# A change to a kernel

A Trainium2 kernel in raw Bass. Each change is traced through the code before it is run; then its result is given, and at the end why.

## The inputs

From the reference program:

~~~python
D_MODEL = 1024
BATCH = 1
SEQ = 512
DEPTH = 1
D_MIX = D_MODEL
CONV_CH = D_MIX // 2
CONV_WIDTH = 31
FOX_HEADS = 8
FOX_HEAD_DIM = 64
FOX_WIDTH = FOX_HEADS * FOX_HEAD_DIM
Q_BLOCK = 128
N_MEM = 256
MEM_HEADS = 4
MEM_HEAD_DIM = 128
MEM_INNER = MEM_HEADS * MEM_HEAD_DIM
D_FF = 4 * D_MODEL
EPS = 1e-6
NEG_INF = -1e30
IN_COLS = 2 * CONV_CH + 3 * FOX_WIDTH + FOX_HEADS
DEPTH_2 = 2
N_MIXERS = 2
N_MLA_LAYERS = (DEPTH_2 + 1) // N_MIXERS
N_HYENA_LAYERS = DEPTH_2 // N_MIXERS
MLA_HEADS = 8
QK_NOPE_DIM = 128
QK_ROPE_DIM = 64
V_HEAD_DIM = 128
Q_LORA_RANK = 384
KV_LORA_RANK = 256
MLA_IN_DIM = Q_LORA_RANK + KV_LORA_RANK + QK_ROPE_DIM
ROPE_THETA = 10000.0
HYENA_ORDER = 2
HYENA_EMB_DIM = 33
HYENA_FILTER_WIDTH = 64
HYENA_FAST_DECAY = 0.3
HYENA_SLOW_DECAY = 1.5
HYENA_TARGET = 1e-2
SHORT_CONV_WIDTH = 3
D_FF_2 = 2816
FFN_CONV_WIDTH = 3
NORM_EPS = 1e-5
RMS_EPS = 1e-6
DEEPNORM_ALPHA = (2.0 * DEPTH_2) ** 0.25
DEEPNORM_BETA = (8.0 * DEPTH_2) ** -0.25
def setup_inputs(seed=0):
    out = dict(first_inputs(seed))
    for name, value in second_inputs(seed + 1).items():
        if name != "x":
            out[name + "_2"] = value
    return out
def setup_inputs(seed=0):
    import zlib
    import numpy as np
    out = dict(_drawn_inputs(seed))
    spreads = {}
    factors = {'mla_g_q_2': 8.0,
     'mla_g_kv_2': 8.0,
     'hy_freq_2': 4.566,
     'hy_d_bias_2': 4.884,
     'ln1_b_2': 2.675}
    for name, (base, spread) in spreads.items():
        noise = np.random.default_rng([zlib.crc32(name.encode()), seed]).standard_normal(out[name].shape)
        drawn = base * np.exp(spread * noise) if base else spread * noise
        out[name] = __import__('jax').numpy.asarray(drawn.astype(out[name].dtype))
    for name, factor in factors.items():
        out[name] = (out[name] * factor).astype(out[name].dtype)
    return out
~~~

## The kernel

This version passes the check below. Parts that the changes do not touch are left out, as marked.

~~~python
from contextlib import ExitStack
import numpy as np
import concourse.bass as bass
from concourse import mybir
F = mybir.dt.float32
R = mybir.dt.float32r
I32 = mybir.dt.int32
ALU = mybir.AluOpType
ACT = mybir.ActivationFunctionType
AX = mybir.AxisListType.X
S = 512
D = 1024
# ... lines 13 to 77 left out
UNITS = [(sgn, o, c, rb) for o in range(2) for sgn in range(2) for c in range(2) for rb in range(2)]
class Quiet:
    def then_inc(self, sem, n):
        return self
QUIET = Quiet()
class Values:
# ... lines 84 to 87 left out
    def up(self, sem, *names, by=1):
        n = self.count[id(sem)] = self.count.get(id(sem), 0) + by
        for name in names:
            self.value[name] = (sem, n)
        return sem, by
    def now(self, sem):
        return sem, self.count.get(id(sem), 0)
    def at(self, *name):
        if not self.final:
            return None, 0
        return self.value[name]
class Lane:
    def __init__(self, eng):
        self.eng, self.passed = eng, {}
    def wait_ge(self, sem, value):
        if self.eng is None or self.passed.get(id(sem), 0) >= value:
            return
        self.eng.wait_ge(sem, value)
        self.passed[id(sem)] = value
    def mm(self, out, lhs, rhs, start, stop, shared=False):
        if self.eng is None:
            return QUIET
        if shared:
            return self.eng.matmul(out, lhs, rhs, start=start, stop=stop, skip_group_check=True)
        return self.eng.matmul(out, lhs, rhs, start=start, stop=stop)
    def mm3(self, out, lh, ll, rh, rl, start, stop, shared=False):
        self.mm(out, ll, rh, start, False, shared)
        self.mm(out, lh, rl, False, False, shared)
        return self.mm(out, lh, rh, False, stop, shared)
# ... lines 117 to 126 left out
    def copy(self, out, src, scale=1.0):
        return self.act(out, src, ACT.Copy, scale)
# ... lines 129 to 140 left out
    def low(self, out, src, high):
        return self.tt(out, src, high.bitcast(F), ALU.subtract)
# ... lines 143 to 158 left out
        self.n, self.order, self.slot, self.before = n, [], {}, {}
# ... lines 160 to 162 left out
        self.before[name] = self.order[k - self.n] if k >= self.n else None
# ... lines 164 to 208 left out
def build(nc, t):
    es = ExitStack()
    BASE = 16512
    def sb(name, kb, shape, dt=F):
        return nc.alloc_sbuf_tensor_at(name, shape, dt, offset=BASE + int(kb * 1024))
    def sem(name):
        return es.enter_context(nc.semaphore(name))
    with es:
        psum = [es.enter_context(nc.psum_tensor(f"ps{i}", [128, 512], F)) for i in range(8)]
        acc, act_tile, dve_tile, pool_tile = sem("acc"), sem("act_tile"), sem("dve_tile"), sem("pool_tile")
# ... lines 219 to 229 left out
        V = Values()
        up, at, now = V.up, V.at, V.now
# ... lines 232 to 239 left out
        IDT = sb("IDT", 75, [128, 128])
        ONE = sb("ONE", 75.5, [128, 128])
        IDR = sb("IDR", 76, [128, 128], R)
        MKR = sb("MKR", 76.5, [128, 128], R)
        SWAP = sb("SWAP", 76.5, [128, 128])
        SM = sb("SM", 77, [128, 256])
        TMP = [sb(f"TMP{i}", 78 + 2 * i, [128, 512]) for i in range(6)]
# ... lines 247 to 258 stand in the diff
        FH = sb("FH", A + 116.25, [128, 64], R)
        FL = sb("FL", A + 116.5, [128, 64], R)
        E0 = [TMP[4][0:1, :], TMP[5][0:1, :]]
        EB = sb("EB", 34, [16, 128])
        KD, XD = t["kd"], t["xd"]
        HH = sb("HH", A, [128, 8, 512], R)
        HL = sb("HL", A + 16, [128, 8, 512], R)
# ... lines 266 to 312 left out
        CQH = sb("CQH", A + 32, [128, 3, 512], R)
        CQL = sb("CQL", A + 38, [128, 3, 512], R)
        CVH = sb("CVH", A + 44, [128, 2, 512], R)
        CVL = sb("CVL", A + 48, [128, 2, 512], R)
# ... lines 317 to 349 left out
        def par(name, i=0, p=slice(0, 128)):
# ... lines 351 to 354 left out
        def bank(*group):
            return psum[bank_of[group]]
        def sums_of(nb, *group):
            return bank(*group)[:, 0:SUMW * nb:SUMW]
        def tmp(*name):
            return TMP[ring.slot[name]]
        def blk(i):
            return slice(128 * i, 128 * i + 128)
        def turning(o, j):
            return TMP[4 + j % 2] if o else tmp("zt", 0, j)
        def rows(o, m):
            return 2 + (CH["dft_z"][0] + m) % 2 if o and m < 2 else m % 2
        def half(c):
            return slice(512 * c, 512 * c + 512)
        def tokens(c):
            return slice(0, 512) if c is None else slice(256 * c, 256 * c + 256)
        def piece(c):
            return (0,) if c == 0 else ()
        def gated_here(o, m):
# ... lines 374 to 379 stand in the diff
            c = 128 if i == 1 else 0
            return bank("fs", h, max(i, 1))[:, c:c + 128 * (i + 1)]
        def turned(j):
            return slice((0, 512, 896)[j], (512, 896, 1280)[j])
        def tensor_program(pe):
            turn, held, tenant, begun = [0], set(), [None] * 8, set()
            def open_bank(*group, hold=False):
# ... lines 387 to 412 left out
            def column_sum(parts, nb=4, first=0):
                for group, ap, need, freed, done in parts:
                    ps = bank(*group) if group in begun else open_bank(*group, hold=True)
                    pe.wait_ge(*at(*need))
                    for b in range(nb):
                        ins = pe.mm(ps[:, SUMW * b:SUMW * b + SUMW], ap[:, blk(first + b)], ONE[:, 0:SUMW],
# ... lines 419 to 429 left out
            def spread(*group, slot, nb=4):
                ps = open_bank(*group)
                pe.wait_ge(*at("col", *group))
                for b in range(nb):
                    ins = pe.mm(ps[:, blk(b)], SM[:, slot + b:slot + b + 1].to_broadcast([128, 128]), IDT[:],
                                b == 0, b == nb - 1, shared=True)
                ins.then_inc(*up(acc, group))
            def keep_busy(products, n, *spent):
                wh, _ = place(n)
                pe.wait_ge(*at("w_high", n))
                for _ in range(products):
                    pe.mm(bank(*spent)[:], IDR[:], wh[:, 0:512], True, True, shared=True)
            def total(*group, ap, need, hold=False):
                ps = open_bank(*group, hold=hold)
                pe.wait_ge(*at(*need))
                pe.mm(ps[:], ONE[:], ap, True, True).then_inc(*up(acc, group))
            def gemm(group, chunks, KT, MT, operand, need, after=None, between=None, base=0, head=True, within=None,
                     halves=None, tail=None):
                def step(ps, m, k, wh, wl, h=None, *sub):
# ... lines 449 to 452 left out
                    return pe.mm3(ps[:, p], wh[:, col:col + 128], wl[:, col:col + 128], rh[:, p], rl[:, p],
# ... lines 454 to 509 left out
            for l in range(3):
                for c in range(2):
                    p = slice(256 * c, 256 * c + 256)
                    ps = open_bank("mlp", l, c)
                    pe.wait_ge(*at("f1"))
                    if l == 0:
                        pe.wait_ge(*at("zf"))
                        lhs, rhs = SM[0:33, 0:64], TMP[1][0:33, p]
                    else:
                        pe.wait_ge(*at("sin", l - 1, c))
                        lhs, rhs = SM[0:64, 64 * l:64 * l + 64], TMP[0 if l == 1 else 3][0:64, p]
                    pe.mm(ps[0:64, 0:256], lhs, rhs, True, True).then_inc(*up(acc, ("mlp", l, c)))
            def make_h(sgn, o, c, rb):
# ... lines 523 to 532 stand in the diff
                    for m in range(nm):
                        ps = open_bank("sp", o, kind, m, c)
                        for kt in range(2):
                            col = kt * 128 * nm + 128 * m + 1024 * part
                            q = 2 * (part ^ (m // 2)) + kt
                            pe.wait_ge(*at("hp", part, o, q, c))
                            ins = pe.mm3(ps[:], wh[:, col:col + 128], wl[:, col:col + 128], HPH[:, part, q, half(c)],
                                         HPL[:, part, q, half(c)], kt == 0, kt == 1)
                        last = [("w_used", n)] * (m == nm - 1 and c == 1 and o == 1 and kind != "c")
                        ins.then_inc(*up(acc, ("sp", o, kind, m, c), *last))
                        if between and m < 2:
                            between(c, m)
            for c in range(2):
                for rb in range(2):
                    make_h(0, 0, c, rb)
            spectrum(0, 0, "c", 0, 4, lambda c, rb: make_h(1, 0, c, rb))
            spectrum(1, 0, "x", 0, 1)
            spectrum(0, 0, "s", 1, 4, lambda c, rb: make_h(0, 1, c, rb))
            spectrum(0, 1, "c", 0, 4, lambda c, rb: make_h(1, 1, c, rb))
# ... lines 552 to 558 left out
            for k in range(8):
                pe.wait_ge(*at("hn", 0, k))
                ins = pe.mm3(ps[0:8, :], FH[:, 8 * k:8 * k + 8], FL[:, 8 * k:8 * k + 8], *feat(k), k == 0, k == 7)
# ... lines 562 to 564 left out
            def turn_f(n):
                if n == 0:
                    ps = open_bank("ft_")
                    pe.wait_ge(*at("fs_"))
                    for b in range(4):
                        ins = pe.turn(ps[:, 8 * b:8 * b + 8], FZ[:, blk(b)], IDT[0:8, 0:8])
# ... lines 571 to 581 left out
            for k in range(4):
                ins = pe.mm(ps[0:8, 128 * k:512], SM[:, 128 + 8 * k:136 + 8 * k], DG[:, 0:512 - 128 * k], k == 0, k == 3)
# ... lines 584 to 586 left out
            for c, n in enumerate(CH["win_v"]):
                wh, wl = chunk(n)
                for b in range(4):
                    for k in range(4):
                        kk = 4 * c + k
                        ins = pe.mm3(vb[b][:], HH[:, kk, blk(b)], HL[:, kk, blk(b)], wh[:, 512 * k:512 * k + 512],
# ... lines 593 to 598 left out
            def qk_tile(n):
# ... lines 600 to 603 left out
                for k in range(8):
                    col = (2 * k + n % 2) * 128
                    ins = pe.mm3(ps[:], wh[:, col:col + 128], wl[:, col:col + 128], *feat(k), k == 0, k == 7)
                ins.then_inc(*up(acc, ("qk", n), *[("w_used", CH["win_qk"][n // 2])] * (n % 2)))
            def fox_s(h):
                pb, j, ab, g = 64 * (h % 2), h // 2, 32 * (h % 4), h // 4
                hd = slice(pb, pb + 64)
                for i in (0, 2, 3):
                    open_bank("fs", h, max(i, 1))
                for i in range(4):
                    nk = 128 * (i + 1)
                    pe.mm(logits(h, i)[:, nk - 128:nk], IDR[:], MKR[:], i != 1, False, True)
                for q in range(4):
                    pe.wait_ge(*at("aug", q, g))
                for i in range(4):
                    pe.mm(logits(h, i), QA[ab:ab + 4, g, blk(i)], KA[ab:ab + 4, g, 0:128 * (i + 1)], False, False, True)
                pe.wait_ge(*at("q", j))
                pe.wait_ge(*at("k", j))
                for i in range(4):
                    nk = 128 * (i + 1)
                    ins = pe.mm3(logits(h, i), QH[hd, j, blk(i)], QL[hd, j, blk(i)], KH[hd, j, 0:nk], KL[hd, j, 0:nk],
# ... lines 625 to 637 left out
            def fox_pv(h):
                ps = open_bank("fo", h)
                for j in range(4):
                    q = slice(TOFS[j] + 128 * j, TOFS[j] + 512)
                    pe.wait_ge(*at("pt", h, min(j, 2)))
                    pe.wait_ge(*at("vv", j))
                    ins = pe.mm3(ps[:, 128 * j:512], VH[:, j, blk(h // 2)], VL[:, j, blk(h // 2)], PTH[:, q], PTL[:, q],
                                 j == 0, j == 3, shared=True)
                ins.then_inc(*up(acc, ("fo", h)))
            def mem_k(c, *tiles):
# ... lines 648 to 650 left out
                for k in range(8):
                    pe.wait_ge(*at("hm", k))
                    for m in tiles:
                        col = (2 * k + m) * 128
                        ins = pe.mm3(ps[m][:, 0:256], wh[:, col:col + 128], wl[:, col:col + 128], HMH[k],
# ... lines 656 to 686 left out
            def post(s, name):
                reserve("yp", s)
                close("yp", s)
                first = (("ys", s), DG, ("yacc", s, 5), None)
                last = (("ys", s), tmp(name, 7), ("ysq", s, 7), (name, 7))
                column_sum([(("ys", s), tmp(name, 6), ("ysq", s, 6), (name, 6), None),
                            (*(last if s == 3 else first), None), (*(first if s == 3 else last), ("ys", s))])
# ... lines 694 to 697 left out
            def mem_v(c, b):
                n = CH["w_mv"][c]
                wh, wl = chunk(n)
                for k in range(4):
                    kk = 4 * c + k
                    ins = pe.mm3(vb[b][:], HMH[kk][:, blk(b)], HML[:, kk, blk(b)], wh[:, 512 * k:512 * k + 512],
# ... lines 704 to 711 left out
            def mem_q(n):
# ... lines 713 to 715 left out
                for k in range(8):
                    col = (2 * k + n % 2) * 128
                    pe.wait_ge(*at("hn", 1, k))
                    ins = pe.mm3(ps[:], wh[:, col:col + 128], wl[:, col:col + 128], *feat(k), k == 0, k == 7)
                ins.then_inc(*up(acc, ("mq", n), *[("w_used", w)] * (n % 2)))
            def mem_s(h):
                for i in range(4):
# ... lines 723 to 727 left out
                    ins = pe.mm3(ps[:, c:c + 256], QMH[:, h, blk(i)], QML[:, h, blk(i)], KMH[:, h, :], KML[:, h, :],
# ... lines 729 to 805 left out
            def swap(*group, src, need):
# ... lines 807 to 809 left out
                pe.mm(ps[:], SWAP[:], src, True, True).then_inc(*up(acc, group))
# ... lines 811 to 856 left out
            def mla_s(h):
                p, hh = h // 2, h % 2
                for i in range(4):
# ... lines 860 to 862 left out
                    pe.mm3(ps[:], QNH[:, hh, blk(i)], QNL[:, hh, blk(i)], KNH[:, hh, :], KNL[:, hh, :], True, False)
                    pe.wait_ge(*at("qr", p, hh))
                    pe.wait_ge(*at("kr"))
                    pe.mm(ps[:], QR[hh][:, blk(i)], KRL[:], False, False)
                    pe.mm(ps[:], QR[hh][:, blk(i)], KRH[:], False, True).then_inc(*up(acc, ("ls", h, i)))
            def mla_t(h):
                for j in range(4):
                    ps = open_bank("lt", h, j)
                    for i in range(4):
                        pe.wait_ge(*at("lp", h, i))
                        ins = pe.turn(ps[:, blk(i)], PA[:, i, blk(j)], IDT[:])
                    ins.then_inc(*up(acc, ("lt", h, j)))
            def mla_pv(h):
                ps = open_bank("lo", h)
                for j in range(4):
                    pe.wait_ge(*at("lpt", h, j))
                    pe.wait_ge(*at("vl", h // 2, j // 2))
                    ins = pe.mm3(ps[:], V2H[:, j, blk(h % 2)], V2L[:, j, blk(h % 2)], PAH[:, j, :], PAL[:, j, :],
# ... lines 881 to 968 left out
            def turn_z(o, j):
                ps = open_bank("tz", o, j)
                pe.wait_ge(*at("zs", o, j))
                for tb in range(4):
                    ins = pe.turn(ps[:, blk(tb)], turning(o, j)[:, blk(tb)], IDT[:])
# ... lines 974 to 978 left out
            def to_spectrum(o, m, part, c):
# ... lines 980 to 983 left out
                for kt in range(2):
# ... lines 985 to 987 left out
                    ins = pe.mm3(ps[:], wh[:, col:col + 128], wl[:, col:col + 128],
                                 ZH[:, odd + kt, half(c)], ZL[:, odd + kt, half(c)], kt == 0, kt == 1)
                ins.then_inc(*up(acc, ("zf", o, m, part, c), *[("w_used", n)] * (o and m == 3 and part * c)))
            for o in range(2):
# ... lines 992 to 997 left out
                def istep(m, k):
# ... lines 999 to 1004 left out
                    return pe.mm3(pss[m][:, 256 * h:256 * h + 256], YH[o][k][:, blk(m)], YL[:, k, blk(m)],
# ... lines 1006 to 1033 left out
        def scalar_program(act):
            done = [0]
            def weights(n):
                while done[0] <= min(n, len(CHUNKS) - 1):
# ... lines 1038 to 1043 left out
                    act.copy(place(i)[0][:, 0:cols], W32[s][:, 0:cols]).then_inc(*up(w_high, ("w_high", i)))
            def out(*names):
                return up(act_tile, *names)
            def high(dst, src, name, scale=1.0):
                act.copy(dst, src, scale).then_inc(*out((*name, "hi")))
            act.wait_ge(*at("ones"))
            act.act(SM[64:128, 255:256], ONE[64:128, 0:1], ACT.Sin)
            def sine(l):
                for c in range(2):
                    a = TMP[3 if l == 1 else 0][0:64, 256 * c:256 * c + 256]
                    act.wait_ge(*at("arg", l, c))
                    act.act(a, a, ACT.Sin, -TURN).then_inc(*out(("sin", l, c)))
            def wp_high(sgn, o, c):
                q = 1024 * sgn + 512 * c
# ... lines 1058 to 1064 stand in the diff
                    if o == 1:
                        act.wait_ge(*at("sp", 0, "s" if sgn else "c", 3, c))
# ... lines 1067 to 1072 stand in the diff
            sine(2)
# ... lines 1074 to 1080 stand in the diff
            h_high(0, 0, 0, 0)
            weights(0)
            h_high(0, 0, 0, 1)
            act.wait_ge(*at("idt"))
            act.copy(IDR[:], IDT[:])
            act.wait_ge(*at("mk"))
            act.copy(MKR[:], TMP[5][:, 0:128]).then_inc(*out(("mkr",)))
# ... lines 1088 to 1090 left out
            high(FH[:], F32[:], ("wfh",))
            h_high(0, 0, 1, 1)
            turn = [0]
            def stage(o, kind, m, c):
# ... lines 1095 to 1101 left out
                act.copy(staged(k), bank("sp", o, kind, m, c)[:]).then_inc(
                    *out(("stage", k), ("free", "sp", o, kind, m, c)))
            def x_high(k):
# ... lines 1105 to 1107 left out
                act.act(HH[:, k, :], X[:, k, :], ACT.Identity, par("g_mix_pre", k)).then_inc(*out(("hn", 0, k, "hi")))
# ... lines 1109 to 1140 left out
            def scale_out(name):
# ... lines 1142 to 1144 left out
                act.copy(RS[:], bank("rs", name)[:]).then_inc(*out(("rscale", name), ("free", "rs", name)))
# ... lines 1146 to 1153 left out
            act.wait_ge(*now(act_tile))
            act.act(e1, e1, ACT.Exp, -1.0).then_inc(*out())
            act.wait_ge(*now(act_tile))
# ... lines 1157 to 1161 left out
            def products(first, last):
                for w in range(first, last + 1):
# ... lines 1164 to 1176 left out
            high(CHI[:], bank("cum")[0:8, :], ("cum_",))
            act.wait_ge(*now(act_tile))
            act.copy(NHI[:], CHI[:].bitcast(F), -1.0).then_inc(*out(("nhi",)))
            act.wait_ge(*at("cum_"))
            act.copy(NLO[:], CLO[:].bitcast(F), -1.0).then_inc(*out(("nlo",)))
# ... lines 1182 to 1191 left out
            for b in range(4):
                act.wait_ge(*at("v", b))
                act.wait_ge(*at("inv", "xs"))
                act.act(VH[:, b, :], bank("v", b)[:], ACT.Identity, SM[:, 4 + b:5 + b]).then_inc(*out(("vv", b, "hi")))
                products(9 + 2 * b, 10 + 2 * b)
            root(("ms",), 24, "eps6", 2)
            def qk_high(n):
# ... lines 1199 to 1205 left out
                high((KH if n % 2 else QH)[:, n // 2, :], tmp("qk", n)[:], ("k" if n % 2 else "q", n // 2))
# ... lines 1207 to 1231 left out
            def fox_turned(h):
                for j in range(3):
# ... lines 1234 to 1237 left out
                    high(PTH[:, q], bank("ft", h, j)[:, 0:q.stop - q.start], ("pt", h, j))
            def fox_high(h):
                hd = slice(64 * (h % 2), 64 * (h % 2) + 64)
                act.wait_ge(*at("fo", h))
                high(QH[hd, h // 2, :], bank("fo", h)[hd, :], ("cat", 4 + h // 2) if h % 2 else ("att", h))
            def mem_k_high(*tiles):
                for n in tiles:
                    act.wait_ge(*at("mk", n))
                    high(KMH[:, n, :], bank("mk", n)[:, 0:256], ("km", n))
            def memory_high(first, last):
                for k in range(first, last + 1):
                    act.wait_ge(*at("mnt", k))
                    high(HMH[k], tmp("mn", k)[:, 0:256], ("hm", k))
            def silu(j):
# ... lines 1252 to 1254 left out
                act.wait_ge(*now(act_tile))
                high(HH[:, j, :], CO[:, j, :], ("cat", j))
# ... lines 1257 to 1264 left out
            for h in range(8):
# ... lines 1266 to 1279 left out
                if h == 0:
                    act.wait_ge(*at("mr"))
                    act.copy(MRS[:], bank("mr")[:, 0:256]).then_inc(*out(("mrs",), ("free", "mr")))
# ... lines 1283 to 1292 left out
            def y_out(s, name, Y, group, n, *need):
# ... lines 1294 to 1296 left out
                act.copy(Y[:, n, :], bank(group, n)[:]).then_inc(*out(("y", s, n)))
# ... lines 1298 to 1300 left out
            def post(s, Y, g2, *need):
                for k in range(8):
# ... lines 1303 to 1309 left out
                    elif k:
                        act.act(HH[:, k, :], X[:, k, :], ACT.Identity, par(g2, k)).then_inc(*out(("hn", s, k, "hi")))
# ... lines 1312 to 1417 left out
            act.wait_ge(*now(act_tile))
# ... lines 1419 to 1423 left out
            for c, n in enumerate(CH["mla_in"]):
                weights(n + 1)
                for m in (2 * c, 2 * c + 1):
                    i = m - 1
                    act.wait_ge(*at("mi", m))
                    if m:
                        for k in range(8):
                            act.wait_ge(*at("xr", 3, k))
                        act.copy(CQF[:, i, :], bank("mi", m)[:]).then_inc(*out(("cqf", i)))
# ... lines 1433 to 1435 left out
                    else:
                        act.wait_ge(*at("angle"))
                        act.copy(KRS[:], bank("mi", 0)[:]).then_inc(*out(("krs",)))
# ... lines 1439 to 1449 left out
            def query(p):
# ... lines 1451 to 1453 left out
                act.copy(QRS[:], bank("uq", p, 2)[:]).then_inc(*out(("qrs", p)))
# ... lines 1455 to 1532 left out
            def deep_norm(d):
# ... lines 1534 to 1539 left out
                for c in range(2):
                    p = tokens(c)
                    for k in range(1 - c, 8):
                        act.wait_ge(*at("xn", d, k, *piece(c)))
                        act.act(HH[:, k, p], X[:, k, p], ACT.Identity, 1.0, par(b, k)).then_inc(
                            *out(("hn", 4 + d, k, "hi", *piece(c))))
# ... lines 1546 to 1554 left out
            def deep_norm_whole(d, split):
                g, b = ("ln2_g0", "ln2_b0") if d == 1 else ("ln2_g1", "ln2_b1")
                deep_root(d, None)
                if not split:
                    act.wait_ge(*at("mu", d, None))
                    act.copy(RS[:], bank("mu", d, None)[:]).then_inc(*out(("mus",)))
                    act.wait_ge(*at("rstd", d, None))
                    act.copy(DG[:], bank("rstd", d, None)[:]).then_inc(*out(("rstds",)))
                for k in range(8):
# ... lines 1564 to 1568 left out
                    act.act(X[:, k, :], X[:, k, :], ACT.Identity, par(g, k), par(b, k)).then_inc(
                        *out(("x1", d, k), ("hn", 4 + d, k, "hi")))
            def ffn(l):
                for c, n in enumerate(CH[f"up2_{l}"]):
                    weights(n + 1)
                    for i in (2 * c, 2 * c + 1):
# ... lines 1575 to 1579 left out
                        act.copy(PADB[i % 4][:, 1:513], bank(("fu", l), i)[:]).then_inc(
# ... lines 1581 to 1606 left out
            def z_high(o, j):
# ... lines 1608 to 1611 left out
                high(ZH[:, :, blk(j)], p3, ("zh", o, j))
            for c, n in enumerate(CH["hy_in"]):
                weights(n + 1)
                for i in (2 * c, 2 * c + 1):
                    act.wait_ge(*at("hy", i))
                    act.wait_ge(*at(*(("hyu", i - 2) if i >= 2 else ("hpads",))))
                    act.copy(PADH[i % 2][:, 1:513], bank("hy", i)[:]).then_inc(*out(("hpad", i), ("free", "hy", i)))
                    if 11 <= i < 19:
                        z_high(0, i - 11)
            def y_high(o, k):
# ... lines 1622 to 1629 left out
                high(YH[o][k][:], YF[:, k, :], ("yh", o, k))
            def hy_high(k):
                act.wait_ge(*at("z2", 1, k))
                act.wait_ge(*at("zf", 1, 3, 1, 1))
                act.copy(HYH[:, k, 0:256], VG[0][:, k, 0:256]).then_inc(*out(("hz", k, "hi1")))
                act.copy(HYH[:, k, 256:512], VG[0][:, k, 511:255:-1]).then_inc(*out(("hz", k, "hi2")))
# ... lines 1636 to 1657 left out
        def vector_program(dve):
            taps = [0]
            def out(*names):
                return up(dve_tile, *names)
# ... lines 1662 to 1671 left out
            def low(dst, src, hi, name, *names):
                dve.wait_ge(*at(*name, "hi"))
                dve.low(dst, src, hi).then_inc(*out(name, *names))
# ... lines 1675 to 1683 left out
            def reduce_angle(arg, P, *names):
                kq = TMP[4][0:P, :]
                dve.wait_ge(*now(dve_tile))
                dve.ts(kq, arg, 1.0 / TWO_PI, MAGIC, ALU.mult, ALU.add).then_inc(*out())
                dve.wait_ge(*now(dve_tile))
                dve.ts(kq, kq, MAGIC, None, ALU.subtract).then_inc(*out())
                for c in (C1, C2, C3):
                    dve.wait_ge(*now(dve_tile))
                    dve.stt(arg, kq, -c, arg, ALU.mult, ALU.add).then_inc(*out())
                dve.wait_ge(*now(dve_tile))
                dve.ts(arg, arg, PI_IN, -PI_IN, ALU.min, ALU.max).then_inc(*out(*names))
            def layer(l):
                for c in range(2):
                    p = slice(256 * c, 256 * c + 256)
                    arg, kq = bank("mlp", l, c)[0:64, 0:256], TMP[4][0:64, p]
                    dve.wait_ge(*now(dve_tile))
                    dve.wait_ge(*at("mlp", l, c))
                    dve.ts(arg, arg, SM[0:64, 192 + l:193 + l], SM[0:64, 196:197], ALU.add, ALU.mult).then_inc(*out())
                    dve.wait_ge(*now(dve_tile))
                    dve.ts(kq, arg, MAGIC, None, ALU.add).then_inc(*out())
                    dve.wait_ge(*now(dve_tile))
                    dve.stt(TMP[3 if l == 1 else 0][0:64, p], kq, MAGIC, arg, ALU.subtract, ALU.subtract).then_inc(
                        *out(("arg", l, c), ("free", "mlp", l, c)))
            def keep_first(n):
                sgn, o, c, rb = UNITS[n]
                if sgn or rb:
# ... lines 1710 to 1712 left out
                if o:
                    dve.wait_ge(*at(f"e00{c}"))
                dve.wait_ge(*at("h", 0, o, 0, c))
                dve.cast(E0[c], bank("h", 0, o, 0, c)[0:1, :]).then_inc(*out(("first", o, c)))
            def h_decay(n):
                sgn, o, c, rb = UNITS[n]
                dve.wait_ge(*at("h", sgn, o, rb, c))
# ... lines 1720 to 1725 stand in the diff
                b = bank("h", sgn, o, 2 + rb, c)
                dve.wait_ge(*at("h", sgn, o, 2 + rb, c))
                dve.tt(b[:], b[:], DEC[:, 2 + rb, half(c)], ALU.mult).then_inc(*out(("hd", n)))
            def h_sum(n):
                sgn, o, c, rb = UNITS[n]
                dve.wait_ge(*at("hd", n))
                dve.tt(bank("h", sgn, o, rb, c)[:], TMP[n % 2][:], bank("h", sgn, o, 2 + rb, c)[:], ALU.add).then_inc(
                    *out(("ht", sgn, o, rb, c)))
            def h_difference(n):
                sgn, o, c, rb = UNITS[n]
                b = bank("h", sgn, o, 2 + rb, c)
                dve.tt(b[:], TMP[n % 2][:], b[:], ALU.subtract).then_inc(
                    *out(("ht", sgn, o, 2 + rb, c), *[("tf", "fa", n % 2)] * (n >= 14)))
            def h_low(n, d):
                sgn, o, c, rb = UNITS[n]
                q = 2 * d + rb
                low(HPL[:, sgn, q, half(c)], bank("h", sgn, o, q, c)[:], HPH[:, sgn, q, half(c)],
                    ("hp", sgn, o, q, c), ("free", "h", sgn, o, q, c))
            for l in range(3):
# ... lines 1745 to 1757 stand in the diff
                    h_mirror(n)
                    h_sum(n)
                    h_difference(n)
# ... lines 1761 to 1766 stand in the diff
            inverse(("xcol",), 0, [("inv", "xs"), ("col", "rs", 0)])
            for k in range(24, 36):
                dve.wait_ge(*at("kd", k))
            dve.wait_ge(*at("sp", 1, "s", 3, 1))
            dve.fill(U[:, :, 0:30], 0.0).then_inc(*out(("u0",)))
            bf = PAR[:, POFF["b_forget"]:POFF["b_forget"] + 8]
            dve.wait_ge(*at("f"))
# ... lines 1774 to 1785 left out
            dve.wait_ge(*now(dve_tile))
# ... lines 1787 to 1835 left out
            for b in range(4):
                dve.wait_ge(*at("vv", b, "hi"))
# ... lines 1838 to 1855 left out
            def maximum(group, nk, scale, slot):
# ... lines 1857 to 1860 left out
                dve.wait_ge(*now(dve_tile))
# ... lines 1862 to 1875 left out
            def fox_low(h):
                hd = slice(64 * (h % 2), 64 * (h % 2) + 64)
                low(QL[hd, h // 2, :], bank("fo", h)[hd, :], QH[hd, h // 2, :],
                    ("cat", 4 + h // 2) if h % 2 else ("att", h), ("free", "fo", h))
            def scaled_memory(first, last):
                for k in range(first, last + 1):
# ... lines 1882 to 1931 left out
            def post(s, Y, g, g2):
                inverse(("ys", s), 8, [("col", "rps", s)])
                dve.wait_ge(*at("free", *earlier["yp", s]))
                for k in range(10):
# ... lines 1936 to 1947 left out
                    if k == 0:
                        dve.wait_ge(*at("xr", s, 0))
                        if g2 is None:
                            dve.cast(HH[:, 0, :], X[:, 0, :]).then_inc(*out(("hn", s, 0, "hi")))
                        else:
                            dve.ts(HH[:, 0, :], X[:, 0, :], par(g2), None, ALU.mult).then_inc(*out(("hn", s, 0, "hi")))
                    if k == 0 or k > 2:
                        j = max(k - 2, 0)
                        dve.wait_ge(*at("hn", s, j, "hi"))
# ... lines 1957 to 1961 left out
            def residual_whole(s, Y, g):
                inverse(("ys", s), 8, [("col", "rps", s)])
                dve.wait_ge(*at("free", *earlier["yp", s]))
                for k in range(8):
# ... lines 1966 to 1974 left out
                    if k == 0:
                        dve.wait_ge(*at("xr", s, 0))
                        dve.cast(HH[:, 0, :], X[:, 0, :]).then_inc(*out(("hn", s, 0, "hi")))
                    if k in (0, 2):
                        j = k // 2
                        dve.wait_ge(*at("hn", s, j, "hi"))
                        dve.low(HL[:, j, :], X[:, j, :], HH[:, j, :]).then_inc(*out(("hn", s, j)))
            def add_squares(s, Y, start=1, end=7):
                for k in range(start, end + 1):
                    dve.wait_ge(*at("hsq", s, k))
                    if k > 1:
                        dve.wait_ge(*now(dve_tile))
# ... lines 1987 to 2058 left out
            for n in range(32):
# ... lines 2060 to 2064 left out
                dve.wait_ge(*now(dve_tile))
# ... lines 2066 to 2076 left out
            dve.wait_ge(*now(dve_tile))
# ... lines 2078 to 2090 left out
            def low_part(name, k, ready):
                hi, lo = (CQH, CQL) if name == "nq" else (CVH, CVL)
# ... lines 2093 to 2100 left out
            def rope(plain, copied, swapped, dst, name):
# ... lines 2102 to 2107 left out
                dve.wait_ge(*now(dve_tile))
# ... lines 2109 to 2188 left out
            def moments(d, c):
# ... lines 2190 to 2194 left out
                dve.wait_ge(*now(dve_tile))
                dve.tt(sq, mu, mu, ALU.mult).then_inc(*out())
                dve.wait_ge(*now(dve_tile))
# ... lines 2198 to 2204 left out
            def deep_norm(d, group):
# ... lines 2206 to 2217 left out
                def hn_low(k, c):
                    p = tokens(c)
                    dve.wait_ge(*at("hn", 4 + d, k, "hi", *piece(c)))
# ... lines 2221 to 2231 left out
                for c in range(2):
# ... lines 2233 to 2235 left out
                    for k in range(9):
                        if k < 8:
                            scaled(k, c)
                        if c == 0 and k == 0:
                            dve.wait_ge(*at("xn", d, 0, 0))
                            dve.ts(HH[:, 0, 0:256], X[:, 0, 0:256], par(b), None, ALU.add).then_inc(
                                *out(("hn", 4 + d, 0, "hi", 0)))
# ... lines 2243 to 2254 left out
            def deep_norm_whole(d, split):
# ... lines 2256 to 2267 left out
                for k in range(9):
# ... lines 2269 to 2273 left out
                    if split and k == 0:
                        dve.wait_ge(*at("xn", d, 0))
                        dve.ts(HH[:, 0, :], X[:, 0, :], par(g), par(b), ALU.mult, ALU.add).then_inc(
                            *out(("hn", 4 + d, 0, "hi")))
# ... lines 2278 to 2285 left out
            def ffn(l):
                for n in range(44):
# ... lines 2288 to 2293 left out
                    dve.wait_ge(*now(dve_tile))
                    dve.stt(o, q[:, 1:513], par(cw, 3 * j + 1), o, ALU.mult, ALU.add).then_inc(*out())
                    dve.wait_ge(*now(dve_tile))
# ... lines 2297 to 2313 left out
            def z_low(o, j):
                p3 = bank("tz", o, j)[:].rearrange("p (a c) -> p a c", a=4)
                low(ZL[:, :, blk(j)], p3, ZH[:, :, blk(j)], ("zh", o, j), ("free", "tz", o, j))
            for n in range(24):
# ... lines 2318 to 2321 left out
                dve.wait_ge(*now(dve_tile))
                dve.stt(y[:], q[:, 1:513], par("w_short", 3 * n + 1), y[:], ALU.mult, ALU.add).then_inc(*out())
                dve.wait_ge(*now(dve_tile))
# ... lines 2325 to 2337 left out
            def products(o, m, c):
                kb = KB[rows(o, m)]
                kr, ki = kb[:, half(c)], kb[:, 1024 + 512 * c:1536 + 512 * c]
                kr2 = kr if m else KX[o][:, half(c)]
# ... lines 2342 to 2357 left out
            def inverse_low(k):
                n = CH["dft_i"][0]
                p = slice(1024 + 128 * (k - 1), 1280 + 128 * (k - 1))
# ... lines 2361 to 2363 left out
            for o in range(2):
# ... lines 2365 to 2377 left out
                for m in range(8):
# ... lines 2379 to 2388 left out
                    dve.wait_ge(*now(dve_tile))
                    dve.tt(v1, v1, ps[:, 256:512], ALU.add).then_inc(*out())
                    dve.tt(v2, v2, ps[:, 256:512], ALU.subtract).then_inc(*out(("zv", o, m), ("free", "zi", o, m)))
                    if gated_here(o, m):
                        dve.wait_ge(*now(dve_tile))
# ... lines 2394 to 2410 left out
        def pool_program(pool):
            done = [0]
            def weights(n):
                while done[0] <= min(n, len(CHUNKS) - 1):
# ... lines 2415 to 2421 left out
                    for q in range(0, cols, step):
                        p = slice(q, q + step)
                        ins = pool.low(place(i)[1][:, p], W32[s][:, p], place(i)[0][:, p])
                    ins.then_inc(*up(w_low, ("w_low", i)))
            def out(*names):
                return up(pool_tile, *names)
            def wp(sgn, o, c):
                c0 = 2048 * o + 512 * c
                pool.wait_ge(*at("fw"))
                if o:
                    pool.wait_ge(*at("fh3", 1))
                    pool.wait_ge(*at("wp", 1 - sgn, sgn, c))
                if (sgn, o, c) == (1, 0, 1):
                    pool.wait_ge(*at("mlp", 2, 1))
                pool.tt(filter_sum(sgn, o, c), FW[:, c0:c0 + 512], FW[:, c0 + 1024:c0 + 1536],
                        ALU.subtract if sgn else ALU.add).then_inc(*out(("wpt", sgn, o, c)))
# ... lines 2438 to 2444 stand in the diff
            wp_low(0, 0, 0)
            wp(1, 0, 0)
            wp_low(0, 0, 1)
# ... lines 2448 to 2462 stand in the diff
                    if k > 1:
                        pool.wait_ge(*at(*name, k - 1))
                    pool.wait_ge(*at(*need, 0))
                    pool.wait_ge(*at(*need, k))
                    names = [("tf", *freed, i) for i in ((0, 1) if k == 1 else (k,))] if freed else []
                    pool.tt(dst, tile(0) if k == 1 else dst, tile(k), ALU.add).then_inc(*out((*name, k), *names))
            add_up(DG[:], lambda k: tmp("xs", k)[:], 7, ("xsq",), ("xacc",), ("xs",))
# ... lines 2470 to 2481 left out
            def taps(first, last):
                for w in range(first, last + 1):
# ... lines 2484 to 2508 left out
            for k in range(8):
                pool.wait_ge(*at("hm", k, "hi"))
# ... lines 2511 to 2531 left out
            for k in range(2, 8):
                pool.wait_ge(*at("hn", 3, k, "hi"))
# ... lines 2534 to 2546 left out
            def deep_norm_whole(d, ahead):
                weights(ahead)
                for k in (1, 3, 4, 6):
                    pool.wait_ge(*at("hn", 4 + d, k, "hi"))
# ... lines 2551 to 2592 left out
            for o in range(2):
                for m, c in GROUPS[o]:
# ... lines 2595 to 2600 left out
                    pool.tt(YF[:, 2 * m, half(c)], q[0], q[1], ALU.subtract).then_inc(
                        *out(("yf", o, 2 * m, c), ("tf", "q", o, m, c, 0), ("tf", "q", o, m, c, 1)))
                    pool.wait_ge(*at("yi", o, m, c))
                    pool.tt(YF[:, 2 * m + 1, half(c)], q[2], q[3], ALU.add).then_inc(
# ... lines 2605 to 2633 left out
        def sync_program(sp):
# ... lines 2635 to 2646 left out
            def store_kd(o, row, nm):
                for c in range(2):
                    for m in range(nm):
# ... lines 2650 to 2652 left out
                        sp.dma(KD[o, row + 2 * m, :, half(c)], staged(k)).then_inc(
                            *up(kd_stored[k % 4 if k < 28 else k - 24], ("kd", k), by=16))
            def store_first(o):
                for c in range(2):
                    sp.wait_ge(*at("first", o, c))
# ... lines 2658 to 2739 left out
            first = CH["hy_in"][0]
# ... lines 2741 to 2830 left out
        up = v["ffn_w_up_2"][l]
# ... lines 2832 to 2920 left out
~~~

## The check

Each version is built for the chip and then run in the instruction-level simulator with its race detector on. The run must end, and the outputs must be finite and agree with the reference within bounds. A version can fail by a data race, a semaphore race, a deadlock, NaN or inf, wrong values, a read of memory that it has not written, or a refusal by the build. The simulator fills memory that was never written with NaN and refuses most reads of bytes that still belong to an earlier tile.

## Change 1, to the kernel above

~~~diff
--- before.py
+++ after.py
@@ -247,12 +247,12 @@
         RS, DG = TMP[4], TMP[5]
         A = 90
         FW = sb("FW", A, [64, 4096])
-        WPH = sb("WPH", A + 16, [64, 2048], R)
-        WPL = sb("WPL", A + 24, [64, 2048], R)
+        WP = sb("WP", A + 16, [128, 2048], R)
+        HS = [sb(f"HS{i}", A + 24 + 2 * i, [128, 512]) for i in range(4)]
         HPH = sb("HPH", A + 32, [128, 2, 4, 1024], R)
         HPL = sb("HPL", A + 64, [128, 2, 4, 1024], R)
         DEC = sb("DEC", A + 96, [128, 4, 1024])
-        H3H = sb("H3H", A + 112, [64, 512], R)
+        H3 = sb("H3", A + 112, [128, 512], R)
         H3L = sb("H3L", A + 114, [64, 512], R)
         STG = [sb(f"STG{k}", 32 + 2 * k if k < 4 else A + 88 + 2 * k, [128, 512])[:] for k in range(12)]
         F32 = sb("F32", A + 116, [128, 64])
@@ -374,6 +374,8 @@
             return o == 1 or m % 2 == 0
         def filter_sum(sgn, o, c):
             return TMP[2 + c][0:64, :] if o or sgn else STG[c][0:64, :]
+        def low_on_pool(n):
+            return n > 3
         def staged(k):
             return STG[k % 4 if k < 28 else k - 24]
         def logits(h, i):
@@ -523,10 +525,13 @@
                 for q in (rb, 2 + rb):
                     ps = open_bank("h", sgn, o, q, c)
                     pe.wait_ge(*at("fh3", q // 2))
+                    w = 1024 * sgn + 512 * c
+                    pe.wait_ge(*at("wp", sgn, o, c, "hi"))
+                    pe.mm(ps[:], H3L[:, blk(q)], WP[0:64, w:w + 512], True, False)
+                    pe.wait_ge(*at("fh3", q // 2, "twin"))
                     pe.wait_ge(*at("wp", sgn, o, c))
-                    w = 1024 * sgn + 512 * c
-                    pe.mm3(ps[:], H3H[:, blk(q)], H3L[:, blk(q)], WPH[:, w:w + 512], WPL[:, w:w + 512],
-                           True, True).then_inc(*up(acc, ("h", sgn, o, q, c)))
+                    pe.mm(ps[:], H3[:, blk(q)], WP[:, w:w + 512], False, True).then_inc(
+                        *up(acc, ("h", sgn, o, q, c)))
             def spectrum(n, o, kind, part, nm, between=None):
                 wh, wl = chunk(n)
                 for c in range(2):
@@ -1058,7 +1063,7 @@
                 act.wait_ge(*at("wpt", sgn, o, c))
                 if o == 1:
                     act.wait_ge(*at("h", sgn, 0, 3, 1))
-                high(WPH[:, q:q + 512], filter_sum(sgn, o, c), ("wp", sgn, o, c))
+                high(WP[0:64, q:q + 512], filter_sum(sgn, o, c), ("wp", sgn, o, c))
             def h_high(sgn, o, c, rb):
                 for q in (rb, 2 + rb):
                     act.wait_ge(*at("ht", sgn, o, q, c))
@@ -1067,6 +1072,13 @@
                         if sgn == 0:
                             act.wait_ge(*at("sp", 0, "x", 0, c))
                     high(HPH[:, sgn, q, half(c)], bank("h", sgn, o, q, c)[:], ("hp", sgn, o, q, c))
+                n = UNITS.index((sgn, o, c, rb))
+                if low_on_pool(n):
+                    if low_on_pool(n - 4):
+                        p, r, d, b = UNITS[n - 4]
+                        act.wait_ge(*at("hp", p, r, 2 + b, d))
+                    act.copy(HS[n % 4][:], bank("h", sgn, o, 2 + rb, c)[:]).then_inc(
+                        *out(("hc", n), ("free", "h", sgn, o, 2 + rb, c)))
             sine(0)
             sine(1)
             wp_high(0, 0, 0)
@@ -1074,7 +1086,10 @@
             for c in range(2):
                 p = slice(256 * c, 256 * c + 256)
                 act.wait_ge(*at("sin", 2, c))
-                high(H3H[:, p], TMP[0][0:64, p], ("fh3", c))
+                high(H3[0:64, p], TMP[0][0:64, p], ("fh3", c))
+            for c in range(2):
+                p = slice(256 * c, 256 * c + 256)
+                act.copy(H3[64:128, p], TMP[0][0:64, p]).then_inc(*out(("fh3", c, "twin")))
             wp_high(0, 0, 1)
             wp_high(1, 0, 0)
             wp_high(1, 0, 1)
@@ -1720,6 +1735,7 @@
                 dve.wait_ge(*at("dec"))
                 if n == 0:
                     dve.wait_ge(*at("fh3", 1))
+                    dve.wait_ge(*at("fh3", 1, "twin"))
                 dve.tt(TMP[n % 2][:], bank("h", sgn, o, rb, c)[:], DEC[:, rb, half(c)], ALU.mult).then_inc(*out())
             def h_mirror(n):
                 sgn, o, c, rb = UNITS[n]
@@ -1745,13 +1761,13 @@
                 layer(l)
             for c in range(2):
                 p = slice(256 * c, 256 * c + 256)
-                low(H3L[:, p], TMP[0][0:64, p], H3H[:, p], ("fh3", c))
+                low(H3L[:, p], TMP[0][0:64, p], H3[0:64, p], ("fh3", c))
             for n in range(17):
                 if n:
                     h_low(n - 1, 0)
                 if n < 16:
                     h_decay(n)
-                if n:
+                if n and not low_on_pool(n - 1):
                     h_low(n - 1, 1)
                 if n < 16:
                     keep_first(n)
@@ -1761,6 +1777,8 @@
             dve.wait_ge(*at("par"))
             for k in range(8):
                 dve.wait_ge(*at("hn", 0, k, "hi"))
+                if k > 3:
+                    dve.wait_ge(*at("hp", 1, 1, 3, 1))
                 dve.stt(HL[:, k, :], X[:, k, :], par("g_mix_pre", k), HH[:, k, :].bitcast(F), ALU.mult,
                         ALU.subtract).then_inc(*out(("hn", 0, k)))
             weights(2)
@@ -2438,7 +2456,9 @@
             def wp_low(sgn, o, c):
                 q = 1024 * sgn + 512 * c
                 pool.wait_ge(*at("wp", sgn, o, c, "hi"))
-                pool.low(WPL[:, q:q + 512], filter_sum(sgn, o, c), WPH[:, q:q + 512]).then_inc(
+                if o:
+                    pool.wait_ge(*now(pool_tile))
+                pool.low(WP[64:128, q:q + 512], filter_sum(sgn, o, c), WP[0:64, q:q + 512]).then_inc(
                     *out(("wp", sgn, o, c), *[("tf", "fw", c)] * (sgn and o)))
             wp(0, 0, 0)
             wp(0, 0, 1)
@@ -2448,15 +2468,32 @@
             wp(1, 0, 1)
             wp_low(1, 0, 0)
             wp_low(1, 0, 1)
+            pool.wait_ge(*now(pool_tile))
             weights(0)
             weights(1)
             pool.wait_ge(*at("wfh", "hi"))
             pool.low(FL[:], F32[:], FH[:]).then_inc(*out(("wf_",)))
-            for sgn in range(2):
-                for c in range(2):
-                    wp(sgn, 1, c)
-                for c in range(2):
-                    wp_low(sgn, 1, c)
+            def h_low(first, last):
+                for n in range(first, last + 1):
+                    sgn, o, c, rb = UNITS[n]
+                    q = 2 + rb
+                    pool.wait_ge(*at("hc", n))
+                    pool.wait_ge(*at("hp", sgn, o, q, c, "hi"))
+                    pool.low(HPL[:, sgn, q, half(c)], HS[n % 4][:], HPH[:, sgn, q, half(c)]).then_inc(
+                        *out(("hp", sgn, o, q, c)))
+            wp(0, 1, 0)
+            wp(0, 1, 1)
+            h_low(4, 7)
+            wp_low(0, 1, 0)
+            wp_low(0, 1, 1)
+            pool.wait_ge(*now(pool_tile))
+            wp(1, 1, 0)
+            wp(1, 1, 1)
+            h_low(8, 11)
+            wp_low(1, 1, 0)
+            wp_low(1, 1, 1)
+            pool.wait_ge(*now(pool_tile))
+            h_low(12, 15)
             pool.wait_ge(*at("e011"))
             def add_up(dst, tile, n, need, name, freed=None, start=1):
                 for k in range(start, n + 1):
~~~

### Trace

**1. The diff, hunk by hunk.**
- Allocation: WPH/WPL become WP [128,2048] R at A+16..A+24 KiB. HS[0..3] (2 KiB each) take A+24..A+32. H3H [64,512] becomes H3 [128,512] at A+112.
- `low_on_pool(n)`: true for units 4..15.
- `make_h`: three matmuls become two, with K=64 and then K=128. Waits on "hi" and "twin" are added.
- `wp_high`: destination is WP[0:64].
- `h_high`: for n>3, ScalarE also copies the q=2+rb bank to HS[n%4], giving "hc" and "free".
- ScalarE writes H3[0:64], then the twin H3[64:128].
- `h_decay(0)` waits for twin 1.
- VectorE: H3L is taken from H3[0:64], and `h_low(n-1, 1)` is dropped for units above 3.
- HL: k>3 waits for ("hp",1,1,3,1).
- `wp_low`: destination is WP[64:128], with an extra wait for o=1.
- Pool order is changed, with h_low(4,7), (8,11) and (12,15) added.

**2. Arithmetic of `make_h`.** The old sum was H3L·WPH + H3H·WPL + H3H·WPH. The new one is H3L·WP[0:64], start True, then H3·WP over 128 rows, start False. Rows 0..63 give H3H·WPH. Rows 64..127 give twin·WPL. The twin is `act.copy(H3[64:128, p], TMP[0][0:64, p])`, the same rounding into R as the high part. The three products survive. The first matmul starts the bank over all 128 output partitions and 512 columns, so the second adds everywhere. The contraction rows agree: 64 with 64, and 128 with 128.

**3. Are H3 and WP whole before they are read?** The first matmul reads H3L (wait "fh3", q//2) and WP[0:64] (wait "wp"…"hi"). The second waits for the twin and for ("wp",…), which the pool raises after WP[64:128]. For q=0,1 columns 0..255 are read, which is c=0. For q=2,3 it is c=1. The names match `out(("fh3", c, "twin"))` and `high`'s (*name,"hi"). H3[0:64] is covered because "fh3" follows `low`, which waits for "hi". No unwritten row is read.

**4. TMP[0] lifetime.** The twin copies are a later read of TMP[0] by ScalarE. The first overwrite is `h_decay(0)`, which waits for ("fh3",1,"twin"). Twin 1 is issued after twin 0 and counts on the same semaphore, so both reads are done. `h_decay(1)` uses TMP[1].

**5. Rewriting WP for o=1.** `wp_high` with o=1 waits for ("h",sgn,0,3,1), the last product of that sign for o=0. The pool's WP[64:128] write waits for that high part, so it is behind the same matmul. Earlier pool writes of those columns were awaited by the tensor engine before that matmul. filter_sum in TMP[2+c]: wp(0,1,c) waits for ("wp",1,0,c), the last reader, and wp(1,1,c) waits for ("wp",0,1,c). Neither reuse is exposed.

**6. Pool operands on other partitions.** `pool.low(WP[64:128,…], filter_sum, WP[0:64,…])` has both inputs starting at 0 and its output at 64. All are in SBUF, each with 64 partitions stepped by dim 0. The Trainium skill's GPSIMD Engine Reference says that consecutive pool instructions are no barrier between the cores. Could another pool instruction read those bytes unordered? No pool instruction shown reads WP[64:128], and `now(pool_tile)` waits surround the o=1 calls. The skill states native partitions for ordinary work but no refusal of a shifted output. This remains a small legality doubt.

**7. HS slots, by hand.** UNITS[4]=(1,0,0,0), [8]=(0,1,0,0), [12]=(1,1,0,0), [15]=(1,1,1,1).
- n=3: low_on_pool is false, and VectorE's `h_low(3,1)` still runs at trip 4.
- n=4: HS[0], no reuse wait, since n-4=0 is not on the pool and HS is fresh. WPL is gone from that space.
- n=8: HS[0] again, waits for ("hp",1,0,2,0). The pool raises exactly this for unit 4: q=2+0, c=0.
- n=15: HS[3], waits for unit 11, ("hp",0,1,3,1).

The pool reads HS after "hc" and HPH after "hi". Every reuse has its wait.

**8. The PSUM bank and its "free".** ScalarE's high copy and HS copy both follow the wait for ("ht",…,q,c), which VectorE's h_difference raises. "free" sits on the HS copy, the last read for n>3, and VectorE no longer reads that bank. For n≤3, and for q=rb, `low` still frees the bank. Exactly one producer gives each free name.

**9. Waits lost with VectorE's `h_low(n-1,1)`.** It waited for the high part of q=2+rb. Does `h_decay(n)`, writing TMP[n%2], need that? The previous user is unit n-2. `h_low(n-1,0)` waits for ScalarE's high of unit n-1, issued after unit n-2's high, which waited for h_difference(n-2). `h_sum` keeps its own wait for "hd", and that count also covers the TMP write before it. Nothing needed is lost.

**10. HPL in its second use.** The pool's HPL write waits for "hi". Within `h_high`, o=1 waits for ("sp",0,…,3,c), and for sgn=0 also for "x". So the PE reads of the old HPL are finished. `spectrum` waits for ("hp",part,o,q,c), now on pool_tile for these units, through the shared table of values.

**11. HL over WP and HS.** HL is at A+16, 2 KiB per k: k=0..3 cover WP and k=4..7 cover HS. For k<4, VectorE has already waited for all of ("h",1,1,…), so the WP readers are done. For k>3 the wait is for unit 15's pool low, the last in pool order. That closes HS[0..3]. H3 ends at A+114, where H3L begins, and STG[11] ends at A+112.

**12. Can the new pool order lock?** The pool does wp(0,1,·) before h_low(4,7). Those need hc 4..7, from make_h(1,0) in the first spectrum, which needs only wp(1,0). The "s" spectrum reads ("hp",1,0,2..3,0), supplied by that h_low, and then make_h(0,1,0,0) needs wp_low(0,1,0), which follows it. wp(1,1,·) precedes h_low(8,11), whose hc values come from make_h(0,1), issued in the "s" spectrum. make_h(1,1) lies in the next spectrum. ScalarE at n=8 waits for unit 4 and at n=12 for unit 8, both earlier in the pool.

**13. The part that is not printed.** A lock would need ScalarE to issue wp_high(1,1,c) before h_high of unit 7: wpt(1,1,c) now comes after h_low(7). A second one would need a square whose slot is freed by the pool's add_up to stand before h_high(15). ScalarE's order there is in left-out lines. wp_high(1,1) itself waits for unit 7's product, so either order could be written. The printed lines show no cycle.

**14. Weighing.** Data, names, slots and aliases all close. The riskiest new access is HL k=4..7 over HS, closed by `dve.wait_ge(*at("hp", 1, 1, 3, 1))`. What remains is deadlock through ScalarE's unseen order, and then the shifted pool output. The forecast is a pass.

Verdict before the run: it passes the check (chance of passing: 77 in 100).

### Result

The version passed the check. It also gave the right result on a Trainium2 chip.

## Why change 1 passed

A near version failed with a data race:

~~~text
RaceCondition: Single-core race (core 0)
READ(WP_86) without proper synchronization with prior op WRITE(WP_86) which is Activation instruction #13, but this READ is only synchronized with Activation instructions through #12.
Prior Instruction I-1817 : ACT Activation wait:S[pool_tile]>=2 out=[dt.float32r@WP_86_set+512:[[2048, 64], [1, 512]]] in=[dt.float32@STG1_97_set:[[512, 64], [1, 512]], 0, 1, 0] func=ActivationFunctionType.Copy  update:S[act_tile]++1
[cut]
~~~

From that version to this one:

~~~diff
--- before.py
+++ after.py
@@ -527,4 +527,5 @@
                     pe.wait_ge(*at("fh3", q // 2))
                     w = 1024 * sgn + 512 * c
+                    pe.wait_ge(*at("wp", sgn, o, c, "hi"))
                     pe.mm(ps[:], H3L[:, blk(q)], WP[0:64, w:w + 512], True, False)
                     pe.wait_ge(*at("fh3", q // 2, "twin"))
@@ -1735,4 +1736,5 @@
                 if n == 0:
                     dve.wait_ge(*at("fh3", 1))
+                    dve.wait_ge(*at("fh3", 1, "twin"))
                 dve.tt(TMP[n % 2][:], bank("h", sgn, o, rb, c)[:], DEC[:, rb, half(c)], ALU.mult).then_inc(*out())
             def h_mirror(n):
~~~

The easiest place to break was the split of the filter product in `make_h`. The removed `mm3` stood after `pe.wait_ge(*at("wp", sgn, o, c))`. Now the first matmul reads `WP[0:64, w:w + 512]` before that wait, so it needs its own: `pe.wait_ge(*at("wp", sgn, o, c, "hi"))`.

The near version lacks that line, and its message fits. The write is ScalarE's Copy to `WP_86_set+512` over 64 partitions from STG1, after `S[pool_tile]>=2`: `wp_high(0, 0, 1)`. Instruction #12 is likely the twin copy of `c` = 1, issued just before it. The tensor engine had waited for the twin in earlier products, so it was ordered through #12 only. The reader is likely the first matmul of `make_h(0, 0, 1, 0)`, with w = 512. The `c` = 0 block escaped: `wp_high(0, 0, 0)` precedes the "fh3" copies that the tensor engine does wait for.

The rule comes from the code and the message: of its own semaphore's increments a wait covers only those up to its own count, so a read moved ahead of its wait needs another, unless an earlier wait already covers the write, as for the `c` = 0 block. The skill's architecture page agrees that engines synchronize only through semaphores.

The trace in hindsight. Step 3 decided it: the first matmul reads `WP[0:64]` after "hi", the second after the pool's name. Step 4 closed the `TMP[0]` reuse with the twin wait in `h_decay`; no message names that pair, so a version without only that wait is not run. The result settles step 6's doubt on the build and the chip: the pool output at 64 with inputs at 0 was accepted and gave the right result. It also settles step 13: ScalarE's left-out order makes no lock. Steps 9 and 13 rested on that unseen order, step 13 saying so.

To carry over. When one product under a single wait is split into matmuls that read different halves of a buffer, check for each matmul which engine writes its rows and that a wait on that writer's name, or another wait that already covers the write, stands before it.
